# A change to a kernel

A Trainium2 kernel in raw Bass. Each change is traced through the code before it is run; then its result is given, and at the end why.

## The inputs

From the reference program:

~~~python
D_MODEL = 1024
BATCH = 1
SEQ = 512
DEPTH = 1
CHUNK = 64
HEAD_DIM = 64
D_A = 384
HEADS_A = D_A // HEAD_DIM
D_B = 256
HEADS_B = D_B // HEAD_DIM
D_C = 384
HEADS_C = D_C // HEAD_DIM
D_MIX = D_A + D_B + D_C
IN_COLS = 2 * D_A + 3 * D_B + 2 * D_C
CONV_A_WIDTH = 31
CONV_B_WIDTH = 3
SG_BLOCK = 128
PEER_HEADS = 8
D_KEY = 256
N_KEYS = 128
N_EXPERTS = N_KEYS * N_KEYS
TOPK = 16
PEER_BLOCK = 128
PLE_DIM = 256
EPS = 1e-6
D_MIX_2 = D_MODEL
SB_HEADS = 8
SB_HEAD_DIM = 64
SB_WIDTH = SB_HEADS * SB_HEAD_DIM
POOL_WINDOWS = (2, 4, 8, 16)
POOL_GROUPS = len(POOL_WINDOWS)
POOL_WIDTH = D_MIX_2 - SB_WIDTH
POOL_GROUP_DIM = POOL_WIDTH // POOL_GROUPS
IN_PROJ_COLS = 3 * SB_WIDTH + POOL_WIDTH
Q_BLOCK = 128
N_MEM = 256
MEM_HEADS = 4
MEM_HEAD_DIM = D_MODEL // MEM_HEADS
N_EXPERTS_2 = 32
TOP_K = 4
D_FF = D_MODEL
SWIGLU_LIMIT = 7.0
SWIGLU_ALPHA = 1.702
MOE_BLOCK = 128
RMS_EPS = 1e-5
_drawn_inputs = setup_inputs
def setup_inputs(seed=0):
    out = dict(first_inputs(seed))
    for name, value in second_inputs(seed + 1).items():
        if name != "x":
            out[name + "_2"] = value
    return out
def setup_inputs(seed=0):
    import zlib
    import numpy as np
    out = dict(_drawn_inputs(seed))
    spreads = {}
    factors = {'ln_c_b': 2.682,
     'g_mem_q_2': 2.695,
     'b_expert_in_2': 8.0,
     'b_expert_out_2': 8.0,
     'ln_a_b': 2.706,
     'g_ple': 2.695,
     'g_ffn': 3.083}
    for name, (base, spread) in spreads.items():
        noise = np.random.default_rng([zlib.crc32(name.encode()), seed]).standard_normal(out[name].shape)
        drawn = base * np.exp(spread * noise) if base else spread * noise
        out[name] = jnp.asarray(drawn.astype(out[name].dtype))
    for name, factor in factors.items():
        out[name] = (out[name] * factor).astype(out[name].dtype)
    return out
~~~

## The kernel

This version passes the check below. Parts that the changes do not touch are left out, as marked.

~~~python
from contextlib import ExitStack
from itertools import chain
import numpy as np
import concourse.bass as bass
from concourse import mybir
ALU = mybir.AluOpType
ACT = mybir.ActivationFunctionType
F32 = mybir.dt.float32
BF16 = mybir.dt.bfloat16
F16 = mybir.dt.float16
I32 = mybir.dt.int32
U32 = mybir.dt.uint32
AX = mybir.AxisListType.X
P = 128
S = 512
D = 1024
NT = S // P
KD = D // P
# ... lines 19 to 36 left out
NE = 32
# ... lines 38 to 62 left out
for _name, _w in (("g_mix", KD), ("conv_a_w", TA * WA), ("conv_a_b", TA), ("ln_a_g", TA), ("ln_a_b", TA),
                  ("conv_b_w", TB * WB), ("g_ple", KD), ("g_mix_2", KD), ("g_sb", 4), ("g_pool", 4),
# ... lines 65 to 92 left out
        self.at = {label: start + i + 1 for i, label in enumerate(self.labels)}
# ... lines 94 to 97 left out
def build(nc, t, out):
    ctx = ExitStack()
    with ctx:
# ... lines 101 to 107 left out
        X = arena[:, 5 * CHUNK:9 * CHUNK]
# ... lines 109 to 116 left out
        def const(name, lo=0, hi=None):
            o, w = _C[name]
            return cst[:, o + lo:o + (w if hi is None else hi)]
        def param(name, lo=0, hi=None):
            o, w = _Q[name]
            return par[:, o + lo:o + (w if hi is None else hi)]
# ... lines 123 to 129 left out
        pool_done = sem("pool_done")
# ... lines 131 to 136 left out
        at = {"pe": 0, "dve": 0, "act": 0, "pool": 0, "late": 0, "row": 0}
        def steps(eng, labels):
            s = Steps(at[eng], labels)
            at[eng] = s.end()
            return s
        def cols(w, lo, n=NC, k=KD):
# ... lines 143 to 160 left out
        class Projection:
            def __init__(self, c0, src, rows, eps_col, dstT, row_ap):
                self.c0, self.src, self.rows, self.eps_col, self.dstT, self.row_ap = c0, src, rows, eps_col, dstT, row_ap
                self.pe = steps("pe", [x for p, t in (((0, 0), None), ((0, 1), None), ((1, 0), 0), ((1, 1), None), ((2, 0), 1), ((2, 1), None),
# ... lines 165 to 169 left out
                self.dv = steps("dve", dvl)
                self.ac = steps("act", [x for i in range(NT) for x in (("sq", i), ("sd", i))])
# ... lines 172 to 240 left out
        ac = steps("act", [x for i in range(NT) for x in (("sq", i), ("sd", i))])
        pe = steps("pe", [("t", i, hf) for i in range(NT) for hf in range(2)])
        dvl = []
# ... lines 244 to 248 left out
        dv = steps("dve", dvl)
        with nc.Block() as block:
# ... lines 251 to 270 left out
            def _(eng):
                gain = param("g_mix")
# ... lines 273 to 311 left out
        dv = steps("dve", [("pad", c) for c in range(TA)] + [("glu", c) for c in range(TA)]
# ... lines 313 to 315 left out
        ac = steps("act", [x for j in range(NJ) for x in [("z", j)] + (["vsq"] if j == VJ + 1 else [])
                           + (["vsd"] if j == VJ + 2 else [])] + [("asq", 0), ("asd", 0), ("asq", 1)]
                   + [("silu", 0, c) for c in range(TA)] + [("asd", 1, c) for c in range(TA)] + [("silu", 1, c) for c in range(TA)])
        pe = steps("pe", [("z", j) for j in range(NJ)] + ["am", ("mix", 0), ("av", 0)] + [("mix", i) for i in range(1, TC)] + [("av", 1, c) for c in range(TA)])
        mixer_po = steps("pool", ["ws", "pad"] + [("g", c) for c in range(TB)]
# ... lines 321 to 341 left out
        def mixer_scalar(eng):
# ... lines 343 to 364 left out
            def silu(c, part):
                nc.scalar.activation(mixT[:, c, part], acc[:, c, part], ACT.Silu, scale=param("ln_a_g", c, c + 1),
                                     bias=param("ln_a_b", c, c + 1)).then_inc(act_done, 1)
# ... lines 368 to 377 left out
        def mixer_vector(eng):
            def v_norm(k):
                if k == 19:
# ... lines 381 to 385 left out
                    nc.vector.tensor_tensor(v24, v24, over(m24, HD), ALU.subtract).then_inc(dve_done, 1)
# ... lines 387 to 407 left out
            for k in range(WA):
                v_norm(k)
                for c in range(TA):
                    w = param("conv_a_w", c * WA + k, c * WA + k + 1)
                    if k == 0:
                        eng.wait_ge(dve_done, dv["glu", c])
                        ins = nc.vector.tensor_scalar(acc[:, c, :], ya_in[:, c, 0:S], w,
                                                      param("conv_a_b", c, c + 1), ALU.mult, ALU.add)
# ... lines 416 to 421 left out
            for g, part in enumerate((FIRST, OTHERS)):
                nc.vector.tensor_tensor(acc[:, :, part], acc[:, :, part], bank[:, 4:4 + TA, part], ALU.subtract).then_inc(dve_done, 1)
# ... lines 424 to 430 left out
            nc.vector.tensor_tensor(mixed[:, :, FIRST], bank[:, 0:TC, FIRST], param("b_s").rearrange("p (i m) -> p i m", i=TC), ALU.add)\
# ... lines 432 to 434 left out
            for i in range(TC):
                nc.vector.tensor_tensor(mixed[:, i, OTHERS].rearrange("p (t m) -> p t m", t=NT - 1),
                                        bank[:, i, OTHERS].rearrange("p (t m) -> p t m", t=NT - 1),
                                        param("b_s", i * P, (i + 1) * P).rearrange("p (o m) -> p o m", o=1).to_broadcast([P, NT - 1, P]),
# ... lines 439 to 453 left out
        def mixer_tensor(eng):
# ... lines 455 to 483 left out
            eng.wait_ge(pool_done, mixer_po["ws"])
# ... lines 485 to 494 left out
        def mixer_gpsimd(eng):
            eng.wait_ge(late_in, mixer_at)
            eng.tensor_tensor(wsT[:, :, :], wsT[:, :, :],
                              const("wsmask").rearrange("p (o i) -> p o i", o=1).to_broadcast([P, HC, P]),
                              ALU.mult).then_inc(pool_done, 1)
            eng.memset(yb_in[:, :, 0:WB - 1], 0.0).then_inc(pool_done, 1)
            for c in range(TB):
                eng.wait_ge(act_done, ac["z", made[XB + c]])
                eng.tensor_tensor(yb_in[:, c, WB - 1:LB], zT[:, CG + c, :], zT[:, XB + c, :], ALU.mult).then_inc(pool_done, 1)
            eng.wait_ge(pool_done, mixer_po["g", TB - 1])
            dst = [zT[:, CG:CG + TB, :], zT[:, XB:XB + TB, :], yb_t]
            for k in range(WB):
                for c in range(TB):
                    w = param("conv_b_w", c * WB + k, c * WB + k + 1)
                    eng.tensor_scalar(dst[k][:, c, :], yb_in[:, c, k:k + S], w, None, ALU.mult).then_inc(pool_done, 1)
            for k in range(1, WB):
                for c in range(TB):
                    eng.wait_ge(pool_done, mixer_po["t", k, c] if k == 1 else mixer_po["s", k - 1, c])
                    if k > 1:
                        eng.wait_ge(pool_done, mixer_po["t", k, c])
                    eng.tensor_tensor(dst[0][:, c, :], dst[0][:, c, :], dst[k][:, c, :], ALU.add).then_inc(pool_done, 1)
            for c in range(TB):
                eng.wait_ge(pool_done, mixer_po["s", WB - 1, c])
                eng.tensor_tensor(mixT[:, TA + c, :], dst[0][:, c, :], zT[:, BG + c, :], ALU.mult).then_inc(pool_done, 1)
# ... lines 519 to 602 left out
        for item in START + REST:
            TOP[item] = steps("top", (HEAD if item[0] == "head" else GATES)[item[1]])
# ... lines 605 to 617 left out
        last_of, seen = {}, 0
# ... lines 619 to 642 left out
        h_added = sem("h_added")
# ... lines 644 to 664 left out
        extra = sb("extra", [P, 2 * D + 4 * P])
        ROUTER = 2 * D
        wr = extra[:, ROUTER:ROUTER + KD * NE].rearrange("p (k e) -> p k e", k=KD)
        br = extra[:, ROUTER + KD * NE:ROUTER + KD * NE + NE]
        o = 11552
        bexp = X[0:3 * NE, o:o + 3 * D]
        o += 3 * D
        bh = region(o, 3 * D // 2).bitcast(BF16)[0:3 * NE, :]
        o += 3 * D // 2
# ... lines 674 to 680 stand in the diff
            sp.dma_start(br[:, :], t["b_router_2"][0:1, :].to_broadcast([P, NE])).then_inc(late_in, 16)
# ... lines 682 to 699 stand in the diff
            sp.dma_start(repeated[tt % 2][0:BLOCK, :, :], xn_dram[tt * P:tt * P + HALF, :].rearrange("(g p) d -> p g d", g=2))\
              .then_inc(rows_once, 16)
        def replace_rows(eng, tt, g):
            lo = tt * P + HALF + g * BLOCK
            eng.wait_ge(rows_out, 16)
            eng.wait_ge(dot_done, tt * GK + HT - LEAD * (1 - g))
            eng.dma_start(repeated[tt % 2][0:BLOCK, g, :], xn_dram[lo:lo + BLOCK, :]).then_inc(rows_again[g], 16)
        def copy_again_on(eng, tt, g, part):
            x = repeated[tt % 2]
# ... lines 709 to 730 left out
        TILES = [(0, 1), (2,), (3,)]
        PASSES = len(TILES)
        LAST = PASSES - 1
        TOGETHER = (0, 1)
# ... lines 735 to 741 left out
        def late_pass(s):
            return TOGETHER[-1] if s in TOGETHER else s
# ... lines 744 to 766 left out
        def read_last(unit):
            return ("e", unit[1], len(TILES[unit[1]]) - 1, 1) if unit[0] == "pe" else unit
# ... lines 769 to 771 left out
        WS = [len(x) * P for x in TILES]
        nT = [low, of_k(words[:, 0:D], KD), of_k(region(6144, D), KD)]
        xT_ = [high, of_k(words[:, D:2 * D], KD), of_k(region(7168, D), KD)]
        outT = [low, high[:, :, 0:P], high[:, :, P:W]]
        rows1 = [of_k(region(0, 2 * D), 2), of_k(region(0, D), 1), of_k(words[:, 3 * D:4 * D], 1)]
        rows2 = [rows1[0], of_k(region(4096, D), 1), rows1[2]]
# ... lines 778 to 788 left out
        prob = [region(o, len(x) * MH * NMEM).rearrange("p (t h m) -> p t h m", t=len(x), h=MH) for o, x in zip((4096, 0, 5120), TILES)]
# ... lines 790 to 825 left out
        NORMS = ["n1", "f", "n2", "n3", "n4"]
# ... lines 827 to 830 left out
        pel, acl, dvl, pol = [], [], [], []
        def tiles_of(s):
            return range(len(TILES[s]))
        def squared_labels(name, s):
            return [(name + "q", s, i) for i in tiles_of(s)] + [(name + "d", s)]
        def scaled_labels(name, s):
            return [(name + "r", s)] + [(name + "s", s, i) for i in tiles_of(s)]
        def turned_labels(name, s):
            return [(name, s, i, hf) for i in tiles_of(s) for hf in range(2)]
        def unit_labels(name, ss, us=range(4)):
            return [(name, s, u) for u in us for s in ss]
        def norm_labels(name, s, turned=True):
            acl.extend(squared_labels(name, s))
            dvl.extend(scaled_labels(name, s))
            if turned:
                pel.extend(turned_labels(name, s))
                dvl.extend(turned_labels(name + "o", s))
        def score_labels(s):
            n = 2 * len(TILES[s])
# ... lines 850 to 853 left out
        norm_labels("nm", 0)
        pel += [("kv", 0, u) for u in range(8)]
        acl += [("kv", 0, u) for u in range(8)]
        for s in range(PASSES):
            if s == LAST:
                for name, by in (("o2", dvl), ("mq", acl)):
                    pel += unit_labels(name, TOGETHER)
                    by += unit_labels(name, TOGETHER)
                    if name == "o2":
                        for s2 in TOGETHER:
                            acl += squared_labels("n3", s2)
                            dvl += scaled_labels("n3", s2)
# ... lines 866 to 888 stand in the diff
                acl += [("ov", 0, 1), ("ov", 0, 3)]
                dvl += [("ov", 0, 0), ("ov", 0, 2)]
            pel += turned_labels("n2", s)
            dvl += turned_labels("n2o", s)
            pel += [("in2", s, u) for u in range(BEFORE_Z[s])] + [("z", s, 0)] + [("in2", s, u) for u in range(BEFORE_Z[s], 8)]
            acl += [("in2", s, u) for u in range(BEFORE_SOFT[s])] + [("ab", s, 0), ("ex", s, 0), ("ln", s, 0)]
            acl += [("in2", s, u) for u in range(BEFORE_SOFT[s], 8)]
            dvl += [("zc", s, 0)]
            if s == LAST:
                pel += [("ov", 1, k) for k in range(MH)] + [("mo", 0, 0)]
                acl += [("ov", 1, 1), ("ov", 1, 3)]
# ... lines 900 to 903 left out
            for it in range(NG + (s == LAST)):
                here, nxt, g = it < NG, it + 1 < NG, it - POOL_AT
                if s < LAST:
                    pel += [("a", s, it)] + ([("z", s, it + 1)] if nxt else []) + [("pool", s, it), ("o", s, it)]
                    acl += ([("sq", s, it - 1)] if it else []) + [("w", s, it)]
                    acl += [("ab", s, it + 1), ("ex", s, it + 1), ("ln", s, it + 1)] if nxt else []
                    acl += [("po", s, it), ("sq", s, 4 + it)]
                    dvl += [("t1", s, it), ("t2", s, it)] + ([("zc", s, it + 1)] if nxt else []) + [("wm", s, it)]
                    dvl += ([("sp", s, it + 1), ("mk", s, it + 1)] if nxt else []) + [("oc", s, it)]
                else:
                    pel += ([("z", s, it + 1)] if nxt else []) + FILL.get(it, []) + ([("a", s, it)] if here else []) + ([("o", s, it - 1)] if it else [])
                    pel += ([("pool", s, g)] if 0 <= g < 4 else []) + (["psum"] if it == NG else [])
                    acl += [("sq", s, it - 2)] if it >= 2 else []
                    acl += [("ab", s, it + 1), ("ex", s, it + 1), ("ln", s, it + 1)] if nxt else []
                    acl += ([("w", s, it)] if here else []) + ([("po", s, g), ("sq", s, 4 + g)] if 0 <= g < 4 else [])
# ... lines 919 to 921 left out
            pel = [("psum", s) if x == "psum" else x for x in pel] + ([("psum", s)] if s < LAST else []) + [("ssum", s)]
            acl += [("sq", s, 3), ("psd", s), ("ssd", s)]
            dvl += [("prec", s)] + [("sn", s, k) for k in range(4, 8)] + [("srec", s)] + [("sn", s, k) for k in range(4)]
        s = LAST
        pel += unit_labels("o2", [s]) + unit_labels("mo", TOGETHER, [2]) + turned_labels("n3", s) + unit_labels("mq", [s])
        acl += squared_labels("n3", s) + unit_labels("mq", [s])
        dvl += unit_labels("o2", [s]) + scaled_labels("n3", s) + unit_labels("mo", TOGETHER, [2]) + turned_labels("n3o", s)
        sc, xp, mxl, pr = score_labels(s)
        pel += sc + unit_labels("mo", TOGETHER, [3]) + [(kind, s, k) for kind in ("pt", "ov") for k in range(MH)]
        acl += xp + [(kind, s, k) for kind in ("pt", "ov") for k in (1, 3)]
        dvl += mxl + pr + unit_labels("mo", TOGETHER, [3]) + [(kind, s, k) for kind in ("pt", "ov") for k in (0, 2)]
        pel += unit_labels("mo", [s], range(2)) + [x for s2 in TOGETHER for x in turned_labels("n4", s2)]
        pel += unit_labels("mo", [s], range(2, 4)) + turned_labels("n4", s)
        for s2 in range(PASSES):
            acl += squared_labels("n4", s2)
        dvl += [x for s2 in TOGETHER for x in scaled_labels("n4", s2)] + unit_labels("mo", [s], range(2))
        dvl += [x for s2 in TOGETHER for x in turned_labels("n4o", s2)] + unit_labels("mo", [s], range(2, 4))
        dvl += scaled_labels("n4", s) + turned_labels("n4o", s)
        for s in range(PASSES):
            pol += [("pad", s)] + [x for g in range(4) for x in [("win", s, g, i) for i in range(g + 1)] + [("mean", s, g), ("edge", s, g), ("less", s, g)]]
        mid_at = {"pe": Steps(0, pel), "act": Steps(0, acl), "dve": Steps(0, dvl), "pool": Steps(0, pol)}
# ... lines 943 to 962 left out
        for use in pel:
# ... lines 964 to 969 left out
            elif name == "pool":
                claim(use, 7, WHOLE, ("act", ("po", s, use[2])))
            elif name in ("psum", "ssum"):
                claim(use, 7 if name == "psum" else 6, WHOLE, ("act", (name[0] + "sd", s)))
            else:
                ring = [4, 5, 6, 7] if name in ("nm", "kv") else ASIDE_RING if name == "mo" and s < LAST else DURING_RING if s < LAST else AFTER_RING
                rotation[len(ring)] = rotation.get(len(ring), -1) + 1
                if name in ("nm", "n1", "n2", "n3", "n4"):
# ... lines 978 to 982 left out
                elif name in ("pt", "ov"):
# ... lines 984 to 999 left out
        T = [{"nm": T_NM, "kv": T_KV, "n1": 131, "pg": 134, "e": 141, "f": 143, "n2": 145, "in2": 148, "at": 160, "pm": 163},
             {"n1": 194, "pg": 196, "e": 200, "f": 201, "n2": 201, "in2": 204, "at": 209, "pm": 212, "o2": 233, "n3": 244, "mq": 246, "ma": 257},
# ... lines 1002 to 1022 left out
        def added_by(tt):
            return 1 + 3 * tt
        def rows_of_h(s):
            return [h[:, tt, :] for tt in TILES[s]]
        def each_row(x, s):
            return [x[:, i, :] for i in tiles_of(s)]
        def mid_square(eng, name, s, src, junk, ready, eps_col):
            c, n = norm_col(name, s), len(TILES[s])
            yield due_of(name, s)
            for i in range(n):
                for w in ready[i]:
                    eng.wait_ge(*w)
                nc.scalar.activation(junk[i], src[i], ACT.Square, accum_out=stat[:, c + i:c + i + 1])\
                  .then_inc(mid_act, did("act", (name + "q", s, i)))
            eng.wait_ge(*when("act", (name + "q", s, n - 1)))
            nc.scalar.activation(stat[:, c + n:c + 2 * n], stat[:, c:c + n], ACT.Sqrt, scale=1.0 / D, bias=const("eps", eps_col, eps_col + 1))\
              .then_inc(mid_act, did("act", (name + "d", s)))
        def mid_scale(eng, name, s, src, dst, by_row):
            c, n = norm_col(name, s), len(TILES[s])
            yield due_of(name, s) + 1 + LAG[s]
            eng.wait_ge(*when("act", (name + "d", s)))
            nc.vector.reciprocal(stat[:, c + 2 * n:c + 3 * n], stat[:, c + n:c + 2 * n]).then_inc(mid_dve, did("dve", (name + "r", s)))
            eng.wait_ge(*when("dve", (name + "r", s)))
            for i in range(n):
                rstd = stat[:, c + 2 * n + i:c + 2 * n + i + 1]
                if by_row:
                    ins = nc.vector.scalar_tensor_tensor(out=dst[i], in0=src[i], scalar=rstd, in1=grow[:, :], op0=ALU.mult, op1=ALU.mult)
                else:
                    ins = nc.vector.tensor_scalar(dst[i], src[i], rstd, None, ALU.mult)
                ins.then_inc(mid_dve, did("dve", (name + "s", s, i)))
        def mid_turned(eng, name, s, gain, dst):
            for i in tiles_of(s):
                yield due_of(name, s) + 2 + LAG[s]
                for hf in range(2):
                    eng.wait_ge(*when("pe", (name, s, i, hf)))
                    b4 = of_k(bank[:, placed_in[name, s, i, hf], :], 4)
                    d4 = dst[:, 4 * hf:4 * hf + 4, i * P:(i + 1) * P]
                    if gain is None:
                        ins = nc.vector.tensor_copy(d4, b4)
                    else:
                        ins = nc.vector.tensor_tensor(d4, b4, over(gain[:, 4 * hf:4 * hf + 4], P), ALU.mult)
                    ins.then_inc(mid_dve, did("dve", (name + "o", s, i, hf)))
# ... lines 1065 to 1068 left out
        def mid_turn(eng, name, s, part):
            for i in tiles_of(s):
                yield due_of(name, s) + 1 + LAG[s]
                eng.wait_ge(*when("dve", (name + "s", s, i)))
                for hf in range(2):
                    b = begin(eng, (name, s, i, hf))
                    for k in range(4):
                        mm = nc.tensor.transpose(bank[:, b, k * P:(k + 1) * P], part(i, 4 * hf + k), ident)
                    mm.then_inc(mid_pe, did("pe", (name, s, i, hf)))
        def product(eng, name, s, u, src, by_token, ready):
# ... lines 1079 to 1081 left out
            for j in range(len(TILES[s]) if by_token else 2):
                if j == 0 or len(TILES[s]) > 1:
# ... lines 1084 to 1097 left out
        def by_rows(use):
            n = len(TILES[use[1]])
# ... lines 1100 to 1102 left out
        def row_part(rows_):
            return lambda i, k: rows_[:, i, k * P:(k + 1) * P]
        def mid_sp(sp):
# ... lines 1106 to 1109 left out
            def token_side(s):
                lo = TILES[s][0] * P
                sp.dma_start(pT[s], t["p_T"].rearrange("(k p) s -> p k s", p=P)[:, :, lo:lo + WS[s]]).then_inc(pT_in, 16)
            def store_rows(s):
                for i, tt in enumerate(TILES[s]):
# ... lines 1115 to 1118 left out
            for j, unit in enumerate(unit_order):
# ... lines 1120 to 1135 left out
                if unit == ("in2", s, 3):
                    sp.wait_ge(*when("pe", ("e", s, len(TILES[s]) - 1, 1)))
# ... lines 1138 to 1167 left out
        def mid_gpsimd(eng, s):
# ... lines 1169 to 1182 left out
            for g, win in enumerate(WINS):
# ... lines 1184 to 1209 left out
                eng.tensor_tensor(dst, dst, uT[s][:, g, PADU:n], ALU.subtract).then_inc(mid_pool, did("pool", ("less", s, g)))
                prev = ("less", s, g)
        def kv_pe(eng):
# ... lines 1213 to 1215 left out
            yield from mid_turn(eng, "nm", 0, lambda i, k: mem_row[i][:, k // 2, k % 2 * P:(k % 2 + 1) * P])
# ... lines 1217 to 1219 left out
        def kv_act(eng):
            junk = region(8192, 2 * D)
            yield from mid_square(eng, "nm", 0, mem_row, [of_k(junk[:, i * D:(i + 1) * D], 4) for i in range(2)],
# ... lines 1223 to 1228 left out
        def kv_dve(eng):
            yield from mid_scale(eng, "nm", 0, mem_row, mem_row, False)
            yield from mid_turned(eng, "nm", 0, param("g_mem_kv"), memT)
        def mo_pe(eng):
            for u in range(4):
                for s in TOGETHER:
                    ready = [x for c in (0, 2) for x in (when("dve", ("ov", s, c)), when("act", ("ov", s, c + 1)))] if u == 0 else []
                    yield from product(eng, "mo", s, u, xT_[s], True, ready)
        def parts(work, n):
            for _ in range(n):
                next(work, None)
        def mo_dve(eng, u):
# ... lines 1241 to 1247 stand in the diff
                yield due_of("e", s)
                if i == 0:
                    eng.wait_ge(pT_in, 16 * (s + 1))
                    eng.wait_ge(unit_in[unit_at["pe", s, 0][0]], unit_at["pe", s, 0][1])
                for n in range(2):
                    b = begin(eng, ("e", s, i, n))
                    for k in range(2):
                        mm = nc.tensor.matmul(bank[:, b, :], pT[s][:, k, i * P:(i + 1) * P],
                                              unit_words(("pe", s, 0))[:, k * D + n * NC:k * D + (n + 1) * NC], start=k == 0, stop=k == 1)
                    mm.then_inc(mid_pe, did("pe", ("e", s, i, n)))
            if s == LAST:
                for s2 in TOGETHER:
                    yield from turned_prob_pe(eng, s2)
                yield from values_pe(eng, 0)
            yield from mid_turn(eng, "n2", s, row_part(rows1[s]))
# ... lines 1263 to 1270 left out
            for u in range(8):
# ... lines 1272 to 1275 left out
                yield from product(eng, "in2", s, u, nT[s], u in (4, 5), [when("dve", ("n2o", s, len(TILES[s]) - 1, 1))] if u == 0 else [])
# ... lines 1277 to 1364 left out
        def scores_pe(eng, s):
            for j in range(2 * len(TILES[s])):
# ... lines 1367 to 1377 left out
        def turned_prob_pe(eng, s):
            for hd in range(MH):
                yield due_of("ma", s) + 4 + hd // 2
                if hd == 0:
                    eng.wait_ge(*when("dve", ("p", s, 2 * len(TILES[s]) - 1)))
                b = begin(eng, ("pt", s, hd))
# ... lines 1384 to 1387 left out
                mm.then_inc(mid_pe, did("pe", ("pt", s, hd)))
        def values_pe(eng, s):
            for c2 in range(MH):
                yield due_of("ma", s) + 6 + c2 // 2
                eng.wait_ge(*when("act" if c2 % 2 else "dve", ("pt", s, c2)))
                b = begin(eng, ("ov", s, c2))
                for j in range(2):
                    c = 2 * c2 + j
                    for mt in range(TM):
                        mm = nc.tensor.matmul(bank[:, b, j * WS[s]:(j + 1) * WS[s]], vm[:, mt, c * P:(c + 1) * P], nT[s][:, 2 * c2 + mt, :],
                                              start=mt == 0, stop=mt == TM - 1)
                mm.then_inc(mid_pe, did("pe", ("ov", s, c2)))
        def together_pe(eng):
            for u in range(4):
                for s in TOGETHER:
                    yield from product(eng, "o2", s, u, xT_[s], True, [when("dve", ("sn", s, 3))] if u == 0 else [])
            for s in TOGETHER:
                yield from mid_turn(eng, "n3", s, row_part(rows2[s]))
            for u in range(4):
                for s in TOGETHER:
                    ready = [when("dve", ("n3o", s, len(TILES[s]) - 1, 1))] if u == 0 else []
# ... lines 1409 to 1414 stand in the diff
            yield from early_pe(eng, s, mo)
            parts(mo, 2)
            yield from mid_turn(eng, "n3", s, row_part(rows2[s]))
            for u in range(4):
                yield from product(eng, "mq", s, u, nT[s], False, [when("dve", ("n3o", s, 0, 1))] if u == 0 else [])
            yield from scores_pe(eng, s)
            parts(mo, 4)
            yield from turned_prob_pe(eng, s)
            yield from values_pe(eng, s)
            for u in range(4):
                if u == 2:
                    for s2 in TOGETHER:
                        yield from mid_turn(eng, "n4", s2, row_part(rows2[s2]))
                ready = [x for c in (0, 2) for x in (when("dve", ("ov", s, c)), when("act", ("ov", s, c + 1)))] if u == 0 else []
                yield from product(eng, "mo", s, u, xT_[s], True, ready)
            yield from mid_turn(eng, "n4", s, row_part(rows2[s]))
# ... lines 1431 to 1437 stand in the diff
                    eng.wait_ge(dot_done, 2 * GK)
                eng.wait_ge(*when("pe", ("pg", s, u)))
                nc.scalar.activation(gates2[s][:, :, u * W:(u + 1) * W], by_rows(("pg", s, u)), ACT.Tanh, scale=0.5)\
                  .then_inc(mid_act, did("act", ("pg", s, u)))
            yield from mid_square(eng, "f", s, hs, junk, [[when("dve", ("ha", s, i))] for i in tiles_of(s)], 0)
            if s == LAST:
                for s2 in TOGETHER:
                    yield from copies_act(eng, "pt", s2)
            yield from mid_square(eng, "n2", s, hs, junk, [[when("dve", ("fs", s, i))] for i in tiles_of(s)], 1)
# ... lines 1447 to 1477 left out
            def square(k):
                if k >= 4:
                    eng.wait_ge(*when("act", ("po", s, k - 4)))
# ... lines 1481 to 1483 left out
            def pool_out(g):
                use = ("pool", s, g)
                eng.wait_ge(*when("pe", use))
                nc.scalar.activation(xT_[s][:, 4 + g, :], bank[:, placed_in[use], 0:WS[s]], ACT.Copy,
                                     scale=param("pool_scale", g, g + 1)).then_inc(mid_act, did("act", ("po", s, g)))
# ... lines 1489 to 1526 left out
        def softmax_act(eng, s):
            for j in range(2 * len(TILES[s])):
# ... lines 1529 to 1534 left out
        def copies_act(eng, kind, s):
            for k in (1, 3):
                yield due_of("ma", s) + (5 if kind == "pt" else 7) + k // 2
                eng.wait_ge(*when("pe", (kind, s, k)))
                dst = (nT if kind == "pt" else xT_)[s][:, 2 * k:2 * k + 2, :]
                nc.scalar.activation(dst, by_columns((kind, s, k)), ACT.Copy).then_inc(mid_act, did("act", (kind, s, k)))
        def together_act(eng):
            for s in TOGETHER:
                yield from mid_square(eng, "n3", s, rows_of_h(s), each_row(rows2[s], s), [[when("dve", ("o2", s, 3))], []], 1)
            for u in range(4):
# ... lines 1545 to 1550 stand in the diff
            s = LAST
            yield from early_act(eng, s)
            yield from mid_square(eng, "n3", s, rows_of_h(s), each_row(rows2[s], s), [[when("dve", ("o2", s, 3))]], 1)
            for u in range(4):
                query_act(eng, s, u)
            yield from softmax_act(eng, s)
            for kind in ("pt", "ov"):
                yield from copies_act(eng, kind, s)
            for s2 in range(PASSES):
                yield from mid_square(eng, "n4", s2, rows_of_h(s2), each_row(rows2[s2], s2), [[when("dve", ("mo", s2, 3))], []], 1)
        def add_unit(eng, s, use):
            eng.wait_ge(*when("pe", use))
            hv = h[:, TILES[s][0]:TILES[s][-1] + 1, use[2] * W:(use[2] + 1) * W]
# ... lines 1564 to 1571 stand in the diff
                    eng.wait_ge(*when("pe", ("e", s, i, n)))
                    if i == 0 and n == 0:
                        eng.wait_ge(*when("act", ("pg", s, 3)))
                    g = gates2[s][:, i, n * NC:(n + 1) * NC]
                    nc.vector.scalar_tensor_tensor(out=g, in0=g, scalar=1.0, in1=bank[:, placed_in["e", s, i, n], :], op0=ALU.add,
                                                   op1=ALU.mult).then_inc(mid_dve, did("dve", ("em", s, i, n)))
# ... lines 1578 to 1589 stand in the diff
            yield from mid_turned(eng, "n2", s, param("g_mix_2"), nT[s])
            def logits(g):
                eng.wait_ge(*when("pe", ("z", s, g)))
                if g >= len(zs[s]):
                    eng.wait_ge(*when("dve", ("t1", s, g - len(zs[s]))))
                nc.vector.tensor_copy(flat(zs[s][g % len(zs[s])]), flat_banks(s, placed_in["z", s, g])).then_inc(mid_dve, did("dve", ("zc", s, g)))
            def softplus(g):
                x = sp_[s][g % len(sp_[s])]
                eng.wait_ge(*when("act", ("ln", s, g)))
                eng.wait_ge(*when("dve", ("zc", s, g)))
# ... lines 1600 to 1603 left out
            def exponents(g):
# ... lines 1605 to 1610 left out
                nc.vector.tensor_tensor(x, z, a, ALU.subtract).then_inc(mid_dve, did("dve", ("t1", s, g)))
                eng.wait_ge(*when("dve", ("t1", s, g)))
                eng.wait_ge(*when("pe", ("a", s, g)))
                nc.vector.tensor_tensor(flat(x), flat(x), flat_banks(s, placed_in["a", s, g]), ALU.subtract)\
# ... lines 1615 to 1623 left out
            def normed(ks, name, d):
# ... lines 1625 to 1627 left out
                for k in ks:
                    g = param("g_sb", k, k + 1) if k < 4 else param("g_pool", k - 4, k - 3)
# ... lines 1630 to 1636 left out
            if s == LAST:
                yield from copies_dve(eng, "ov", 1)
# ... lines 1639 to 1669 left out
        def softmax_dve(eng, s):
            for j in range(2 * len(TILES[s])):
# ... lines 1672 to 1679 left out
        def shares_dve(eng, s):
            n = 2 * len(TILES[s])
# ... lines 1682 to 1688 left out
        def copies_dve(eng, kind, s):
            for k in (0, 2):
                yield due_of("ma", s) + (5 if kind == "pt" else 7) + k // 2
                eng.wait_ge(*when("pe", (kind, s, k)))
                dst = (nT if kind == "pt" else xT_)[s][:, 2 * k:2 * k + 2, :]
                nc.vector.tensor_copy(dst, by_columns((kind, s, k))).then_inc(mid_dve, did("dve", (kind, s, k)))
        def together_dve(eng):
            for u in range(4):
                for s in TOGETHER:
                    yield unit_due("o2", s, u) + 2
                    add_unit(eng, s, ("o2", s, u))
            for s in TOGETHER:
                yield from mid_scale(eng, "n3", s, rows_of_h(s), each_row(rows2[s], s), False)
            for s in TOGETHER:
# ... lines 1703 to 1708 stand in the diff
            s = LAST
            yield from early_dve(eng, s)
            for u in range(4):
                add_unit(eng, s, ("o2", s, u))
            yield from mid_scale(eng, "n3", s, rows_of_h(s), each_row(rows2[s], s), False)
            mo_dve(eng, 2)
            yield from mid_turned(eng, "n3", s, param("g_mem_q"), nT[s])
            yield from softmax_dve(eng, s)
            yield from shares_dve(eng, s)
            mo_dve(eng, 3)
            for kind in ("pt", "ov"):
                yield from copies_dve(eng, kind, s)
            eng.wait_ge(row_in, row_at + 32)
            for s2 in TOGETHER:
                yield from mid_scale(eng, "n4", s2, rows_of_h(s2), each_row(rows2[s2], s2), True)
            for u in range(4):
                if u == 2:
                    for s2 in TOGETHER:
                        yield from mid_turned(eng, "n4", s2, None, outT[s2])
                add_unit(eng, s, ("mo", s, u))
            yield from mid_scale(eng, "n4", s, rows_of_h(s), each_row(rows2[s], s), True)
            yield from mid_turned(eng, "n4", s, None, outT[s])
        with nc.Block() as block:
# ... lines 1732 to 1773 left out
            def _(eng):
                def find(tt, hd):
# ... lines 1776 to 1802 left out
                    nc.vector.tensor_tensor(ce[:, hd, :], cv, cv[:, 0:1].to_broadcast([P, TOPK]), ALU.subtract).then_inc(top, 1)
# ... lines 1804 to 1866 left out
                def add_tile(tt):
                    eng.wait_ge(row_added, (tt + 1) * GK)
                    b = sum_bank[tt]
                    if tt == 0:
                        nc.vector.tensor_tensor(h[:, tt, :], h[:, tt, :], bank[:, b:b + 2, :].rearrange("p b n -> p (b n)"),
                                                ALU.add).then_inc(h_added, 1)
                    else:
                        nc.vector.tensor_tensor(h[:, tt, 0:NC], h[:, tt, 0:NC], bank[:, b, :], ALU.add).then_inc(h_added, 1)
                        for lo in (0, HALF):
                            hv = h[lo:lo + HALF, tt, NC:D]
                            nc.vector.tensor_tensor(hv, hv, bank[HALF - lo:P - lo, b + 1, :], ALU.add).then_inc(h_added, 1)
# ... lines 1878 to 1926 left out
            def _(eng):
# ... lines 1928 to 1936 left out
                def copy_s(i):
                    g, t0, t1 = STEPS_Q[i]
                    rows_ = slice(row_of(0), NT) if t1 == 1 else slice(0, t1 - t0)
# ... lines 1940 to 1942 left out
                    nc.scalar.activation(scores[:, rows_, g, :], bank[:, 6 + i % 2, :].rearrange("p (t k) -> p t k", t=NT)[:, rows_, :],
# ... lines 1944 to 2037 left out
            def _(eng):
# ... lines 2039 to 2062 left out
                eng.wait_ge(pool_done, mixer_po["out", TB - 1])
# ... lines 2064 to 2101 left out
                for pair in range(NT * GK // PAIR):
                    n = PAIR * pair
                    tt, k = n // GK, n % GK
                    if k == 0 and sum_bank[tt] in sum_bank[0:tt]:
                        eng.wait_ge(h_added, added_by(max(x for x in range(tt) if sum_bank[x] == sum_bank[tt])))
# ... lines 2107 to 2161 left out
        NPAIR = NT * EK
        rsel, psel, caps, beyond, rowa, r2, r64, q2, b2sel, base1, base2, gap = (region(o + i * NPAIR, NPAIR) for i in range(12))
# ... lines 2164 to 2171 left out
        def small(lo, n, dt=F32, rows_=P):
            return extra[0:rows_, lo:lo + n] if dt == F32 else extra[0:rows_, lo:lo + n].bitcast(dt)
# ... lines 2174 to 2232 left out
        dvl = ["ones16", "lt16", "tok16", "lgT", "lg"] + [("mx", i) for i in range(NT)] + [("ix", i) for i in range(NT)] + ["tf", "tsub"]
# ... lines 2234 to 2236 left out
        dvl += [("cap1", 1), ("cap2", 1), ("cap3", 1), ("cap4", 1), "spare", "spare64", "oge", "nb2", "bend2", "bst2", "live2", "selb", "b2sel", "r2",
                "r64", "qge", "q2", "row2", "blk2s", "rowhot2", "blkeq", "blkhot2", "base1", "base2", "gap", "gap2", "frow", "srow",
                "cmpb", "blk2f", "blk2m", "blk2", "esum", "erec", "gk", "slots2"]
        dv = steps("dve", dvl)
        ac = steps("act", ["exp"])
        pe = steps("pe", ["lgT", "lg", "cnt", "rank", "slots0", "slots", "slots2"])
# ... lines 2243 to 2256 left out
        with nc.Block() as block:
            @block.sync
            def _(sp):
                for s, p in enumerate(ORDER):
                    if s == 0:
                        e6 = 0
                    else:
                        if s == 1:
                            sp.wait_ge(dve_done, dv["eati"])
                        e6 = sp.value_load(expert_at[0:1, p:p + 1], min_val=0, max_val=NE - 1) * 6
                    for c in ((0, 1, 3, 4, 2, 5) if s == 1 else range(6)):
                        i = 6 * s + c
# ... lines 2269 to 2275 stand in the diff
                            sp.wait_ge(pe_done, pe["slots2"])
                            sp.wait_ge(dve_done, dv["gk"])
                        if i >= 9:
                            sp.wait_ge(w_used[(i - 9) % 6], (i - 9) // 6 + 1)
                        src = ew[c, :, :] if s == 0 else ew[bass.ds(e6 + c, 1), :, :].rearrange("o p n -> p (o n)")
                        sp.dma_start(slot(placed(s, c)), src).then_inc(w_loaded[placed(s, c)], 16)
                def body(b):
                    e6 = sp.value_load(blk2[0:1, bass.ds(b, 1)], min_val=0, max_val=NE - 1) * 6
                    for c in range(6):
# ... lines 2285 to 2315 left out
            def _(eng):
# ... lines 2317 to 2372 left out
                def bias(b_, nrows, col, one_hot):
                    for tile, lo, width in tiles(nrows):
                        mm = nc.tensor.matmul(bank[tile, b_, 0:width], one_hot[:, 0:nrows], b3[:, col + lo:col + lo + width],
# ... lines 2376 to 2515 left out
            def _(eng):
# ... lines 2517 to 2544 left out
                V(nc.vector.tensor_tensor(tv[:, :, EK:2 * EK], tv[:, :, 0:EK], tv[:, :, 0:1].to_broadcast([P, NT, EK]), ALU.subtract))
# ... lines 2546 to 2610 left out
                V(nc.vector.tensor_tensor(spare, cntf, cape, ALU.subtract))
# ... lines 2612 to 2620 left out
                V(nc.vector.tensor_tensor(bst2, bend2, nb2, ALU.subtract))
# ... lines 2622 to 2626 left out
                V(nc.vector.tensor_tensor(r2, rsel, caps, ALU.subtract))
                eng.wait_ge(dve_done, dv["r2"])
                V(nc.vector.tensor_scalar(r64, r2, 1.0 / 64, None, ALU.mult))
# ... lines 2630 to 2634 left out
                V(nc.vector.scalar_tensor_tensor(out=r2, in0=q2, scalar=-64.0, in1=r2, op0=ALU.mult, op1=ALU.add))
                V(nc.vector.tensor_tensor(b2sel, b2sel, q2, ALU.add))
                eng.wait_ge(dve_done, dv["row2"])
                V(nc.vector.tensor_tensor(rowhot2, line(const("iota", 0, 64), NPAIR, 64), over(r2, 64), ALU.is_equal))
# ... lines 2639 to 2644 left out
                V(nc.vector.scalar_tensor_tensor(out=base2, in0=b2sel, scalar=64.0, in1=r2, op0=ALU.mult, op1=ALU.add))
                eng.wait_ge(dve_done, dv["base2"])
                V(nc.vector.scalar_tensor_tensor(out=gap, in0=base2, scalar=float(OVER_AT), in1=base1, op0=ALU.add, op1=ALU.subtract))
# ... lines 2648 to 2711 left out
        dv = steps("dve", [x for tt in range(NT) for x in [("add", tt, k) for k in range(EK)]
                           + ([("rstd", tt - 1), ("scale", tt - 1)] if tt else [])] + [("rstd", NT - 1), ("scale", NT - 1)])
        ac = steps("act", [x for tt in range(NT) for x in (("sq", tt), ("sd", tt))])
# ... lines 2715 to 2770 left out
def kernel(**inputs):
# ... lines 2772 to 2776 left out
    parts = {
# ... lines 2778 to 2780 left out
        "g_ple": _channels(i["g_ple"][0], KD), "g_mix_2": _channels(i["g_mix_2"][0], KD),
# ... lines 2782 to 2790 left out
    mid = []
    for w in (i["w_mem_kv_2"], i["w_pg"]):
        mid += [w[0].reshape(KD, P, -1, 2 * P).transpose(2, 1, 0, 3).reshape(-1, P, 2 * D)]
    mid += [i["w_pe"][0].reshape(2, P, D).transpose(1, 0, 2).reshape(1, P, 2 * D)]
    for w in (i["w_in_2"], i["w_out_2"], i["w_mem_q_2"], i["w_mem_o_2"]):
        mid += [w[0].reshape(KD, P, -1, 2 * P).transpose(2, 1, 0, 3).reshape(-1, P, 2 * D)]
    arrays["mid_w"] = np.ascontiguousarray(np.concatenate(mid, axis=0))
# ... lines 2798 to 2810 left out
~~~

## The check

Each version is built for the chip and then run in the instruction-level simulator with its race detector on. The run must end, and the outputs must be finite and agree with the reference within bounds. A version can fail by a data race, a semaphore race, a deadlock, NaN or inf, wrong values, a read of memory that it has not written, or a refusal by the build. The simulator fills memory that was never written with NaN and refuses most reads of bytes that still belong to an earlier tile. The race detector takes semaphore waits and drains, with what follows from them, as order. Queue order serves between TensorE's matmuls and transposes, except in the row-tile case below; on another engine it does not order a compute instruction's write after an earlier compute instruction's read, whatever the distance. It also counts as data races, when nothing orders them, two engines on one PSUM bank and 32-partition quadrant, reads included; two matmuls from different row tiles of one tiling mode into one bank and quadrant; and two Pool instructions in which different Q7 cores both read or both write the same 16 partitions, the cores being counted from each operand's start partition. A wait on an engine's compute instruction covers its earlier compute instructions. Most reads of SBUF or PSUM bytes last written under another tensor's name are refused, padding included.

## Change 1, to the kernel above

~~~diff
--- before.py
+++ after.py
@@ -674,7 +674,11 @@
         b3 = spare3[0:3 * NE, :].bitcast(BF16)
         at["late"] += 48 + 32
         r_at = at["late"]
-        po = steps("pool", ["hi", "r1", "mid", "r2", "lo", "midc"])
+        BIAS_PARTS = 6
+        po = steps("pool", [(x, c) for x in ("hi", "r1", "mid", "r2", "lo", "midc") for c in range(BIAS_PARTS)])
+        def bias_part(x, c):
+            w = 3 * D // BIAS_PARTS
+            return x[:, c * w:(c + 1) * w]
         def router_loads(sp):
             sp.wait_ge(*when("pe", ("pool", LAST, 3)))
             sp.dma_start(wr[:, :, :], t["w_router_2"][0].rearrange("(k p) e -> p k e", p=P)).then_inc(late_in, 16)
@@ -682,18 +686,23 @@
             for i in range(3):
                 sp.dma_start(bexp[i * NE:(i + 1) * NE, :], t["b_expert"][:, :]).then_inc(late_in, 16)
         def split_biases(eng):
-            B = bexp
             eng.wait_ge(late_in, r_at)
-            eng.tensor_copy(b3[:, :], B).then_inc(pool_done, 1)
-            eng.wait_ge(pool_done, po["hi"])
-            eng.tensor_tensor(B, B, b3[:, :], ALU.subtract).then_inc(pool_done, 1)
-            eng.wait_ge(pool_done, po["r1"])
-            eng.tensor_copy(bh, B).then_inc(pool_done, 1)
-            eng.wait_ge(pool_done, po["mid"])
-            eng.tensor_tensor(B, B, bh, ALU.subtract).then_inc(pool_done, 1)
-            eng.wait_ge(pool_done, po["r2"])
-            eng.tensor_copy(b3[2 * NE:3 * NE, :], B[2 * NE:3 * NE, :]).then_inc(pool_done, 1)
-            eng.tensor_copy(b3[NE:2 * NE, :], bh[NE:2 * NE, :]).then_inc(pool_done, 1)
+            for c in range(BIAS_PARTS):
+                eng.tensor_copy(bias_part(b3, c), bias_part(bexp, c)).then_inc(pool_done, 1)
+            for c in range(BIAS_PARTS):
+                eng.wait_ge(pool_done, po["hi", c])
+                eng.tensor_tensor(bias_part(bexp, c), bias_part(bexp, c), bias_part(b3, c), ALU.subtract).then_inc(pool_done, 1)
+            for c in range(BIAS_PARTS):
+                eng.wait_ge(pool_done, po["r1", c])
+                eng.tensor_copy(bias_part(bh, c), bias_part(bexp, c)).then_inc(pool_done, 1)
+            for c in range(BIAS_PARTS):
+                eng.wait_ge(pool_done, po["mid", c])
+                eng.tensor_tensor(bias_part(bexp, c), bias_part(bexp, c), bias_part(bh, c), ALU.subtract).then_inc(pool_done, 1)
+            for c in range(BIAS_PARTS):
+                eng.wait_ge(pool_done, po["r2", BIAS_PARTS - 1])
+                eng.tensor_copy(bias_part(b3, c)[2 * NE:3 * NE, :], bias_part(bexp, c)[2 * NE:3 * NE, :]).then_inc(pool_done, 1)
+            for c in range(BIAS_PARTS):
+                eng.tensor_copy(bias_part(b3, c)[NE:2 * NE, :], bias_part(bh, c)[NE:2 * NE, :]).then_inc(pool_done, 1)
         COPY_AT = {56: 1, 120: 2, 184: 3}
         AGAIN_AT = {(tt * GK + HT - LEAD * (1 - g)) // PAIR - 1: (tt, g) for tt in range(1, NT) for g in range(2)}
         def load_rows(sp, tt):
@@ -866,23 +875,30 @@
                             pel += turned_labels("n3", s2)
                         for s2 in TOGETHER:
                             dvl += turned_labels("n3o", s2)
+                acl += squared_labels("n1", s)
                 for s2 in TOGETHER:
                     sc, xp, mxl, pr = score_labels(s2)
                     pel += sc
                     acl += xp
                     dvl += mxl
+                    if s2 == 0:
+                        dvl += scaled_labels("n1", s)
+                pel += turned_labels("n1", s)
+                dvl += turned_labels("n1o", s)
                 for s2 in TOGETHER:
                     dvl += score_labels(s2)[3]
-            norm_labels("n1", s)
+            else:
+                norm_labels("n1", s)
             pel += [("pg", s, u) for u in range(4)]
             pel += [("e", s, i, n) for i in tiles_of(s) for n in range(2)]
             acl += [("pg", s, u) for u in range(4)]
             dvl += [x for i in tiles_of(s) for x in (("em", s, i, 0), ("em", s, i, 1), ("ha", s, i))]
+            if s == LAST:
+                dvl += [("pt", s2, k) for s2 in TOGETHER for k in (0, 2)]
             norm_labels("f", s, False)
             if s == LAST:
                 pel += [(kind, s2, k) for kind, s2 in (("pt", 0), ("pt", 1), ("ov", 0)) for k in range(MH)]
                 acl += [("pt", s2, k) for s2 in TOGETHER for k in (1, 3)]
-                dvl += [("pt", s2, k) for s2 in TOGETHER for k in (0, 2)]
             acl += squared_labels("n2", s)
             dvl += scaled_labels("n2", s)
             if s == LAST:
@@ -1241,7 +1257,8 @@
             for s in TOGETHER:
                 add_unit(eng, s, ("mo", s, u))
         def early_pe(eng, s, mo=None):
-            yield from mid_turn(eng, "n1", s, row_part(rows1[s]))
+            if s < LAST:
+                yield from mid_turn(eng, "n1", s, row_part(rows1[s]))
             for u in range(4):
                 yield from product(eng, "pg", s, u, nT[s], True, [when("dve", ("n1o", s, len(TILES[s]) - 1, 1))] if u == 0 else [])
             for i in tiles_of(s):
@@ -1409,6 +1426,7 @@
                     yield from product(eng, "mq", s, u, nT[s], False, ready)
             for s in TOGETHER:
                 yield from scores_pe(eng, s)
+            yield from mid_turn(eng, "n1", LAST, row_part(rows1[LAST]))
         def last_pe(eng):
             s = LAST
             mo = mo_pe(eng)
@@ -1431,7 +1449,8 @@
         def early_act(eng, s):
             hs, junk = rows_of_h(s), each_row(rows1[s], s)
             free_rows = [(top, searched[1])] if s == 0 else []
-            yield from mid_square(eng, "n1", s, hs, junk, [[(h_added, added_by(TILES[s][-1]))] + free_rows] + [[]], 0)
+            if s < LAST:
+                yield from mid_square(eng, "n1", s, hs, junk, [[(h_added, added_by(TILES[s][-1]))] + free_rows] + [[]], 0)
             for u in range(4):
                 yield unit_due("pg", s, u) + 1
                 if u == 0 and s == 0:
@@ -1545,6 +1564,8 @@
                 for s in TOGETHER:
                     yield unit_due("mq", s, u) + 1
                     query_act(eng, s, u)
+            yield from mid_square(eng, "n1", LAST, rows_of_h(LAST), each_row(rows1[LAST], LAST),
+                                  [[(h_added, added_by(TILES[LAST][-1]))]], 0)
             for s in TOGETHER:
                 yield from softmax_act(eng, s)
         def last_act(eng):
@@ -1564,8 +1585,9 @@
             nc.vector.tensor_tensor(hv, hv, by_rows(use), ALU.add).then_inc(mid_dve, did("dve", use))
         def early_dve(eng, s):
             hs, rows_ = rows_of_h(s), each_row(rows1[s], s)
-            yield from mid_scale(eng, "n1", s, hs, rows_, False)
-            yield from mid_turned(eng, "n1", s, param("g_ple"), nT[s])
+            if s < LAST:
+                yield from mid_scale(eng, "n1", s, hs, rows_, False)
+                yield from mid_turned(eng, "n1", s, param("g_ple"), nT[s])
             for i in tiles_of(s):
                 yield due_of("e", s) + 1
                 for n in range(2):
@@ -1578,12 +1600,12 @@
                 eng.wait_ge(*when("dve", ("em", s, i, 1)))
                 nc.vector.scalar_tensor_tensor(out=hs[i], in0=gates2[s][:, i, :], scalar=0.5, in1=hs[i], op0=ALU.mult, op1=ALU.add)\
                   .then_inc(mid_dve, did("dve", ("ha", s, i)))
+            if s == LAST:
+                for s2 in TOGETHER:
+                    yield from copies_dve(eng, "pt", s2)
             yield due_of("f", s)
             eng.wait_ge(row_in, row_at + 16)
             yield from mid_scale(eng, "f", s, hs, hs, True)
-            if s == LAST:
-                for s2 in TOGETHER:
-                    yield from copies_dve(eng, "pt", s2)
             yield from mid_scale(eng, "n2", s, hs, rows_, False)
             if s == LAST:
                 yield from copies_dve(eng, "ov", 0)
@@ -1703,6 +1725,9 @@
                 yield from mid_turned(eng, "n3", s, param("g_mem_q"), nT[s])
             for s in TOGETHER:
                 yield from softmax_dve(eng, s)
+                if s == 0:
+                    yield from mid_scale(eng, "n1", LAST, rows_of_h(LAST), each_row(rows1[LAST], LAST), False)
+            yield from mid_turned(eng, "n1", LAST, param("g_ple"), nT[LAST])
             for s in TOGETHER:
                 yield from shares_dve(eng, s)
         def last_dve(eng):
@@ -2269,7 +2294,7 @@
                         if i < AHEAD_W:
                             continue
                         if i == 5:
-                            sp.wait_ge(pool_done, po["midc"])
+                            sp.wait_ge(pool_done, po["midc", BIAS_PARTS - 1])
                         if i == 7:
                             sp.wait_ge(rows_in, 16)
                         if i == 8:
~~~

### Trace

**Step 1. The hunks, in order.**
- Hunk 1: `po` becomes six names times `BIAS_PARTS = 6`, and 36 Pool labels replace 6.
- Hunk 2: `split_biases` is cut into column parts of `bexp`, `bh` and `b3`, on `pool_done`.
- Hunk 3: labels for pass LAST = 2. The `n1` squares move ahead of the `xp` labels, the `n1` scale goes between the two `mxl` groups, and `n1o` goes ahead of the `pr` groups. The DVE `pt` labels move ahead of `f`.
- Hunks 4 and 5: the PE transposes of `n1` for LAST move from `early_pe` to the end of `together_pe`.
- Hunks 6 and 7: the ACT square moves from `early_act` to `together_act`, before `softmax_act`.
- Hunks 8 to 10: the DVE scale and turn move into `together_dve`, and `copies_dve(eng, "pt", s2)` goes ahead of the `f` scale.
- Hunk 11: the SP wait becomes `po["midc", BIAS_PARTS - 1]`.

**Step 2. Shapes of the bias parts.** `w = 3 * D // BIAS_PARTS` = 3072 / 6 = 512. Part 0 is columns 0:512, part 3 is 1536:2048, part 5 is 2560:3072. `bh` is `region(o, 3 * D // 2).bitcast(BF16)`, which is 1536 words and so 3072 bf16. `b3[:, :]` was copied whole from a 3072-column `B`. The six parts therefore tile all three buffers exactly. The operands are SBUF operands of the same dtypes as before, with no PSUM operand on Pool.

**Step 3. Does each Pool part wait for its producer?** Let the steps before be p.
- Hi parts count p+1..p+6. r1 part 0 waits p+1, reads `b3` part 0, and overwrites `bexp` part 0, whose reader was hi 0, the same wait.
- r1 part 3 waits p+4, and part 5 waits p+6.
- Mid c waits r1 c and writes `bh` c. r2 c waits mid c, which covers both the `bh` data and mid's read of `bexp`.
- Lo waits `po["r2", 5]` = p+30. It overwrites `b3` rows 64:96, read by r1. The r2 wait covers those earlier reads.
- Midc has no new wait. It reads `bh` rows 32:64 (mid) and overwrites `b3` rows 32:64, and the engine has already passed p+30.

Every pair is ordered by a count.

**Step 4. Do Q7 cores clash?** Counted from the start partition, lo's operands begin at 64, so core 0 takes 64–79, where core 4 had them in the full-height parts. All full-height parts are behind the p+30 wait. The Trainium skill (GPSIMD Engine Reference) warns that consecutive Pool instructions are no barrier between cores. Lo stays on partitions 64–95 and midc on 32–63, so these two share no partition. The six parts of one name use identical cores.

**Step 5. Who else uses the old labels?** The printed reader is SP at `i == 5`, and it now waits for p+36, the last copy. `Steps` lengthens by 30.

**Step 6. Do labels and emission agree on ACT?** `acl` has mq(0,1), then n1q, n1d, then xp(0), xp(1). `together_act` emits `query_act`, `mid_square("n1", LAST)`, `softmax_act`. They agree. In the early part, pg, fq, fd, the pt odd copies and n2 are unchanged.

**Step 7. DVE.** `dvl` has n3o, mxl(0), n1r and n1s, mxl(1), n1o with hf 0 and 1, pr(0), pr(1). The code runs `softmax_dve(0)`, scale, `softmax_dve(1)`, turn, shares. Later it has em, em, ha, then pt (0,0), (0,2), (1,0), (1,2), then fr, fs, n2r. The code matches.

**Step 8. PE.** `pel` has sc(0) (4), sc(1) (2), n1 (2), pg. Because only score labels precede n1 in either version, the order of `pel` and hence of `claim` and the ring is unchanged. `begin` therefore waits for the same bank readers. The transposes are now emitted at the end of `together_pe`, the same place in the stream.

**Step 9. Can the moved n1 close a cycle?** ACT waits `added_by(3)` = 10. The increments are 1 + 3 + 3 + 3 = 10, all of `add_tile(0..3)`, on DVE. DVE must have issued `add_tile(3)` before it waits on `n1d`. The loop has 256 pairs if GK is 128. The printed tables put n1 of pass 1 at 194, two steps after 192, and scores at 257. LAST's table entry and the driver lines are left out. Both generators still yield `due_of("n1", s)`, on DVE plus `1 + LAG[s]`, and a larger due merely delays the items behind it.

Past that point, n1d needs nothing from mx or xp. DVE mx(0) needs PE sc(0). DVE scale needs n1d. PE sc(1) may need xp(0), which needs mx(0), already ahead on DVE. PE n1 needs n1s. DVE n1o needs PE n1, which may need xp banks, for which all the mx steps are ahead. No printed cycle appears.

**Step 10. Does pt before f close a cycle?** DVE pt waits for PE pt. PE pt follows e, whose banks em frees, and em is ahead on DVE. A bank held by an odd pt needs its ACT copy, which follows f's square. That square waits only for ha, which is also ahead on DVE. ACT's fq and fd need no DVE pt. The ov(0) products wait for the pt copies and free their banks later, after n2's scale. That order is unchanged.

**Step 11. Buffers of the earlier n1.** ACT squares into `rows1[2]` = `words[:, 3D:4D]`. `nT[1]` is `words[:, 0:D]` and `xT_[1]` is `words[:, D:2D]`, so these are disjoint. DVE scale writes the same rows after `n1d`. PE reads them after `n1s`.

`nT[2]` is region 6144..7168. `prob[0]` is 4096..6144 (2 × 4 × 256) and `prob[1]` is 0..1024. Both are disjoint from it, so pending softmax data is not overwritten. Where the queries sit is left out. If they lay in 6144.., the n1o write still waits for `when("pe", ("n1", ...))`, and that count lies past all the scores that read them. If they lay in `words[3D:4D]`, the ACT square would hit them before the scores. No printed line shows that.

**Step 12. Data in `h`.** Tile 3 is whole at `h_added` 10. The `o2` and `n3` work of TOGETHER touches tiles 0 to 2 only. ha for tile 3 comes after em, which waits for PE e, later than every n1 read. DVE's n1 scale reads `h` before ha in DVE's queue. PE n1 waits on n1s and ha follows through the e and em waits, so that write is ordered. The DVE pt copies write `nT[0]` and `nT[1]`, whose query-product readers were finished before PE pt.

**Step 13. Weighing.** The printed labels, waits and bank order are consistent, and the Pool chain is closed by the p+30 wait. The riskiest new access is the ACT square writing `words[:, 3D:4D]` ahead of the scores. It is held by the `h_added` 10 wait and by disjointness from the printed tiles. The next risk is the due of n1 against `add_tile(3)`, a possible deadlock in unseen lines. A pass is forecast, with those two as the remaining doubt.

Verdict before the run: it passes the check (chance of passing: 77 in 100).

### Result

The version passed the check.

## Why change 1 passed

A near version failed with a data race:

~~~text
RaceCondition: Serialization hazard (Pool instruction with Q7 core 4 reading SBUF partitions 64-79 then Pool instruction with Q7 core 0 reading SBUF partitions 64-79): the earlier instruction is Pool instruction #626 and engine Pool is only synchronized with Pool instructions through #621 when the current instruction issues; two Q7 cores both reading, or both writing, the same 16 SBUF partitions at the same time can corrupt data and hang the Pool engine (seen on trn2 hardware). Make the Pool engine wait for the earlier instruction's completion before it issues the current one.
Earlier instruction:
[cut]
~~~

From that version to this one:

~~~diff
--- before.py
+++ after.py
@@ -700,5 +700,5 @@
                 eng.tensor_tensor(bias_part(bexp, c), bias_part(bexp, c), bias_part(bh, c), ALU.subtract).then_inc(pool_done, 1)
             for c in range(BIAS_PARTS):
-                eng.wait_ge(pool_done, po["r2", c])
+                eng.wait_ge(pool_done, po["r2", BIAS_PARTS - 1])
                 eng.tensor_copy(bias_part(b3, c)[2 * NE:3 * NE, :], bias_part(bexp, c)[2 * NE:3 * NE, :]).then_inc(pool_done, 1)
             for c in range(BIAS_PARTS):
~~~

The easiest place to break is the step in `split_biases` from full-height parts to the `lo` parts. An `r2` part runs on 96 partitions from partition 0, so core 4 takes 64–79. A `lo` part reads `bias_part(bexp, c)[2 * NE:3 * NE, :]`, which starts at 64, so core 0 takes 64–79.

The near version waited `po["r2", c]`. That covers part c's data, but leaves later `r2` parts in flight. Its message names core 4 then core 0, both reading 64–79, with Pool synchronized through #621 while #626 is outstanding. That gap of five fits `lo` part 0 waiting for `r2` part 0 while `r2` part 5 still runs. The message prints no labels, so this pair is likely.

`eng.wait_ge(pool_done, po["r2", BIAS_PARTS - 1])` closes it: a wait on the last `r2` covers all earlier Pool compute instructions. It also covers `midc`, whose operands start at 32, and which shares no partition with `lo`. Before the change, the single `lo` copy stood behind `eng.wait_ge(pool_done, po["r2"])`, the wait on the only `r2`.

The deciding rule, from the message, is that two Pool cores must not both read, or both write, the same 16 partitions without a wait between. The moved `n1` work is matched by the moved labels.

The trace in hindsight. The forecast was right. Step 4 decided it: it counted core 0 against core 4 on 64–79 and closed the clash with the wait on the last `r2`.

Step 3 is false in "Lo waits `po["r2", 5]` = p+30"; `r2` is the fourth group of six, so the value is p+24. The same "p+30" recurs in step 3's line on midc and in steps 4 and 13; p+30 is the last `lo`, which no printed Pool wait names.

Step 9's "two steps after 192" and "256 pairs" rest on a guess, since no 192 and no value of `PAIR` is printed. Its tile 3 timing and step 11's place of the queries rested on left-out lines. The pass settles both for the simulator; on a chip they were not run.

To carry over. When a Pool operation is cut into column parts and a later one starts at another partition, check that its wait covers every earlier part touching those partitions, not only the part with its data, because the Q7 cores are counted from each operand's start.
